# A change to a kernel

A Trainium2 kernel in Tile. Each change is traced through the code before it is run; then its result is given, and at the end why.

## The inputs

From the reference program:

~~~python
D_MODEL = 2048
BATCH = 1
SEQ = 256
DEPTH = 1
N_HEADS_A = 16
HEAD_DIM_A = 128
Q_RANK = 512
KV_RANK = 256
N_HEADS_IDX = 16
HEAD_DIM_IDX = 64
TOP_K_MAX = 256
Q_BLOCK = 128
N_BUCKETS = 32
MAX_DISTANCE = 128
SSM_EXPAND = 2
D_INNER = SSM_EXPAND * D_MODEL
SSM_HEAD_DIM = 64
N_HEADS_B = D_INNER // SSM_HEAD_DIM
SSM_GROUPS = 8
D_STATE = 128
CONV_WIDTH = 4
CHUNK = 128
D_XBC = D_INNER + 2 * SSM_GROUPS * D_STATE
D_FF = ((8 * D_MODEL // 3 + 255) // 256) * 256
IN_SPLITS = (Q_RANK, KV_RANK, HEAD_DIM_IDX, N_HEADS_IDX, D_INNER, D_XBC, N_HEADS_B, D_MODEL, D_MODEL)
D_IN_PROJ = sum(IN_SPLITS)
EPS = 1e-6
kernel_name = "hybrid_dsa_ssd_gated_block"
~~~

The reference program's inputs, by name, type and shape:

~~~text
x: float32 [1, 256, 2048]
c: float32 [1, 2048]
w_ada: float32 [1, 2048, 12288]
b_ada: float32 [1, 12288]
norm1_g: float32 [1, 2048]
w_in: float32 [1, 2048, 15248]
cq_norm_g: float32 [1, 512]
ckv_norm_g: float32 [1, 256]
kidx_norm_g: float32 [1, 64]
kidx_norm_b: float32 [1, 64]
w_uq: float32 [1, 512, 2048]
w_iq: float32 [1, 512, 1024]
w_uk: float32 [1, 256, 2048]
w_uv: float32 [1, 256, 2048]
rel_bias: float32 [32, 16]
conv_w: float32 [1, 4, 6144]
conv_b: float32 [1, 6144]
dt_bias: float32 [1, 64]
a_log: float32 [1, 64]
d_skip: float32 [1, 64]
ssm_norm_g: float32 [1, 4096]
w_proj_a: float32 [1, 2048, 2048]
w_proj_b: float32 [1, 4096, 2048]
w_out: float32 [1, 2048, 2048]
norm2_g: float32 [1, 2048]
w_gate: float32 [1, 2048, 5632]
w_up: float32 [1, 2048, 5632]
w_down: float32 [1, 5632, 2048]
final_g: float32 [2048]
~~~

## The kernel

This version passes the check below. Parts that the changes do not touch are left out, as marked.

~~~python
from collections import deque
from contextlib import ExitStack
import concourse.bass as bass
import concourse.tile as tile
from concourse import mybir
from concourse._compat import with_exitstack
from concourse.masks import make_identity
F32 = mybir.dt.float32
F32R = mybir.dt.float32r
AF = mybir.ActivationFunctionType
ALU = mybir.AluOpType
PSUM = bass.MemoryType.PSUM
DRAM = bass.MemoryType.DRAM
P = 128
NACC = 4
NSA = 5
LEAD1 = 8
LEAD = 5
AHEAD = 2
BG = (4, 8, 8, 24, 4)
SSD_LAG = 3
OUTC = ((0, 1), (1, 2), (2, 3), (3, 5), (12, 16), (5, 7), (7, 9), (9, 11), (11, 12))
PARTS = (4, 4, 4, 4)
NS = 40
L = 256
D = 2048
KT = D // P
NH = 16
FF = 5632
FT = FF // P
EPS = 1e-6
NEG = -1e30
LOW = -2e38
GONE = -3e38
C_C, C_N1, C_BADA, C_CQ, C_CKV, C_CW, C_CB, C_SSM, C_N2, C_FIN = 0, 16, 32, 128, 132, 134, 326, 374, 406, 422
NCOLS = 438
# ... lines 37 to 59 left out
):
    nc = tc.nc
    act, dve, pool, pe = nc.scalar, nc.vector, nc.gpsimd, nc.tensor
    def open_pool(stack, name, bufs=1, space=None):
        kw = {} if space is None else {"space": space}
        if name in ("pa1", "pa2", "pb1", "pb2", "pc", "pf"):
            kw["reuse_waits"] = "tile"
        return stack.enter_context(tc.tile_pool(name=name, bufs=bufs, **kw))
    cst = open_pool(ctx, "cst")
    wp = open_pool(ctx, "wp", 3)
    hp = open_pool(ctx, "hp")
    tmp = open_pool(ctx, "tmp", 2)
    psa = open_pool(ctx, "psa", NACC, PSUM)
    pss = open_pool(ctx, "pss", 8 - NACC, PSUM)
# ... lines 74 to 77 left out
    def ps_side(name):
        return pss.tile([P, 512], F32, tag="ps", name=name)
# ... lines 80 to 85 left out
    def load_to(n):
        while state["loaded"] < min(n, len(entries)):
# ... lines 88 to 91 left out
            elif LEAD1 <= e < 72 and e % 4 == 3:
                raw = px.tile([P, 2048], F32, tag="rawx", name=f"raw{e}")
            else:
                raw = wp.tile([P, 2048], F32, tag="raw", name=f"raw{e}")
# ... lines 96 to 99 left out
    def process_to(n):
        while state["done"] <= n:
            e = state["done"]
            load_to(max(LEAD1, e + (4 if e + 4 < 72 else 3)))
            entries[e][1](raws.pop(e))
            state["done"] += 1
    def advance():
        for _ in range(len(gens)):
            g = gens.popleft()
            try:
                next(g)
                gens.append(g)
            except StopIteration:
                pass
        if serial:
            try:
                next(serial[0])
            except StopIteration:
                serial.popleft()
    def drain():
        while gens or serial:
            advance()
    class Job:
        def __init__(self, src, fn, pre=None, ticks=1, tk=False, piece=2048):
            self.piece = piece
            self.fn, self.pre, self.ticks, self.tk = fn, pre, ticks, tk
            self.entry = len(entries)
            entries.append((src, self.split))
        def split(self, raw):
            self.wh = wp.tile([P, 16, P], F32R, tag="wh", name=f"wh{self.entry}")
            self.wl = wp.tile([P, 16, P], F32R, tag="wl", name=f"wl{self.entry}")
            whf = self.wh.rearrange("p a b -> p (a b)")
            wlf = self.wl.rearrange("p a b -> p (a b)")
            n = self.piece
            for c in range(0, 2048, n):
                o = slice(c, c + n)
                act.activation(whf[:, o], raw[:, o], AF.Copy)
                dve.tensor_tensor(wlf[:, o], raw[:, o], whf[:, o].bitcast(F32), op=ALU.subtract)
    jobs = []
    def flush():
        while deferred:
            deferred.popleft()[1]()
    def run_jobs():
        for i, job in enumerate(jobs):
            flush()
            process_to(jobs[min(i + AHEAD, len(jobs) - 1)].entry)
            if job.pre:
                job.pre()
            state["job"] = i
            job.fn(job.wh, job.wl)
            while deferred and deferred[0][0] < i:
                deferred.popleft()[1]()
            for _ in range(1 if job.tk else job.ticks):
                advance()
    def mm3(acc, wh, wl, rhs, first, last):
        if acc.shape[1] > L:
            pe.matmul(acc, wh, rhs, start=first, stop=last)
            pe.matmul(acc[:, :L], wl, rhs[:, :L], start=False, stop=last, skip_group_check=True)
            return
        pe.matmul(acc, wh, rhs[:, :L], start=first, stop=False)
        pe.matmul(acc, wh, rhs[:, L:], start=False, stop=False)
        pe.matmul(acc, wl, rhs[:, :L], start=False, stop=last)
    accs = {}
    def product_jobs(key, srcs, order, rhs, post, pre=None, ticks=1, pref=None, wide=False):
        count, seen = {}, {}
        for m, _ in order:
            count[m] = count.get(m, 0) + 1
        def body(part):
            def fn(wh, wl):
                for t, (m, k) in enumerate(part):
                    n = seen.get(m, 0)
                    if n == 0:
                        if pref:
                            pref(m)
                        while deferred and len(deferred) + len(accs) >= NACC:
                            deferred.popleft()[1]()
                        accs[key, m] = psa.tile([P, 512], F32, tag="acc", name=f"acc_{key}_{m}")
                        if not wide:
                            accs[key, m] = accs[key, m][:, :L]
                    acc = accs[key, m]
                    mm3(acc, wh[:, t], wl[:, t], rhs(k), n == 0, n == count[m] - 1)
                    if t < 15 and (t + 1) * ticks // 16 > t * ticks // 16:
                        advance()
                    seen[m] = n + 1
                    if n == count[m] - 1:
                        del accs[key, m]
                        deferred.append((state["job"], lambda m=m, acc=acc: post(m, acc)))
            return fn
        for g, src in enumerate(srcs):
            jobs.append(Job(src, body(order[16 * g : 16 * g + 16]), pre if g == 0 else None, ticks, True))
    def evac(acc, dst):
        lo = tmp.tile([P, L], F32, tag="ev", name="ev", bufs=3)
        act.activation(lo, acc[:, L:], AF.Copy)
        dve.tensor_tensor(dst, acc[:, :L], lo, op=ALU.add)
    def split_act(val, hl):
        act.activation(hl[:, :L], val, AF.Copy)
        dve.tensor_tensor(hl[:, L:], val, hl[:, :L].bitcast(F32), op=ALU.subtract)
    cc = cst.tile([P, NCOLS], F32, name="cc")
    nc.sync.dma_start(cc, cols)
    rw = mxp.tile([P, L], F32, name="rw")
    dsk = mxp.tile([P, 32], F32, name="dsk")
    ident = cst.tile([P, P], F32, name="ident")
    make_identity(nc, ident)
    ones = cst.tile([P, P], F32, name="ones")
    pool.memset(ones, 1.0)
    tri = mxp.tile([P, P], F32, name="tri")
    pool.affine_select(tri, ones, [[1, P]], ALU.is_ge, 0.0, base=0, channel_multiplier=-1)
    rb = cst.tile([32, 16], F32, name="rb")
    eps = cst.tile([P, 1], F32, name="eps")
    pool.memset(eps, EPS)
    cact = cst.tile([P, 16], F32, name="cact")
    a1 = cst.tile([P, 16], F32, name="a1")
    s1 = cst.tile([P, 16], F32, name="s1")
    mods = cst.tile([P, 4, 16], F32, name="mods")
    a2 = cst.tile([P, 16], F32, name="a2")
    dt = mxp.tile([P, 2, 64], F32, name="dt")
    acs = mxp.tile([P, 2, 64], F32, name="acs")
    dend = mxp.tile([P, 64], F32, name="dend")
    ctmp = cst.tile([P, 16], F32, name="ctmp")
    act.activation(ctmp, cc[:, C_C : C_C + 16], AF.Tanh, scale=0.5)
    dve.tensor_scalar(cact, cc[:, C_C : C_C + 16], 0.5, None, op0=ALU.mult)
    dve.scalar_tensor_tensor(cact, ctmp, 1.0, cact, op0=ALU.add, op1=ALU.mult)
    dve.tensor_scalar(cc[:, C_CW : C_CB + 48], cc[:, C_CW : C_CB + 48], 0.5, None, op0=ALU.mult)
    d_z = dr.tile([32, P, L], F32, name="d_z")
    d_sa = dr.tile([16, P, L], F32, name="d_sa")
    d_x1 = dr.tile([16, P, L], F32, name="d_x1")
    d_sga = dr.tile([16, P, L], F32, name="d_sga")
    d_sgb = dr.tile([16, P, L], F32, name="d_sgb")
    d_acs = dr.tile([64, L], F32, name="d_acs")
    d_rb = dr.tile([16, 384], F32, name="d_rb")
    d_tz = dr.tile([16, P, 384], F32, name="d_tz")
    def inv_rms(dst, ps, n):
        act.activation(dst, ps, AF.Sqrt, bias=eps[: dst.shape[0]], scale=1.0 / n)
        dve.reciprocal(dst, dst)
    def rms_cols(sums, n, name):
        ps = ps_side(name)
        for c in range(2):
            for i, s in enumerate(sums):
                pe.matmul(
                    ps[:, c : c + 1], s[:, c * P : c * P + P], ones[:, 0:1], start=(i == 0), stop=(i == len(sums) - 1)
                )
        r = tmp.tile([P, 2], F32, tag="rcol", name="rcol")
        inv_rms(r, ps[:, 0:2], n)
        return r
    def rms_all(r, name):
        ps = ps_side(name + "b")
        for c in range(2):
            pe.matmul(
                ps[:, c * P : c * P + P], r[:, c : c + 1].to_broadcast([P, P]), ident, start=True, stop=True
            )
        return ps[:, :L]
    def rms_rows(sums, n, name):
        return rms_all(rms_cols(sums, n, name), name)
    h = hp.tile([P, KT, 512], F32R, tag="h", name="h")
    A = {}
    sta, sts, st0 = ExitStack(), ExitStack(), ExitStack()
    pa = open_pool(sta, "pa")
    A["kv"] = pa.tile([P, 2, 512], F32R, name="kvs")
    A["cq"] = pa.tile([P, 4, 512], F32R, name="cqs")
    A["sc"] = pa.tile([P, 384], F32, name="sc")
    pS = open_pool(sts, "ps_part")
    part = pS.tile([P, NS, L], F32, name="part")
# ... lines 262 to 264 left out
    xs0 = p0.tile([P, KT, L], F32, name="xs0")
    for q in range(4):
        nc.sync.dma_start(xs0[:, 4 * q : 4 * q + 4], x[4 * q : 4 * q + 4].rearrange("k p t -> p k t"))
    def norm1():
        sqa = tmp.tile([P, L], F32, tag="zt", name="sqa")
        for k in range(KT):
            sq = tmp.tile([P, L], F32, tag="zv", name="sq") if k else sqa
            act.activation(sq, xs0[:, k], AF.Square)
            if k:
                dve.tensor_tensor(sqa, sqa, sq, op=ALU.add)
        act.activation(sqa, rms_rows([sqa], D, "n1"), AF.Copy)
        for k in range(KT):
            pool.tensor_tensor(xs0[:, k], xs0[:, k], sqa, op=ALU.mult)
    norm1()
    def ada1_entries(k0, n):
# ... lines 280 to 283 left out
        def fn_for(a, b):
            def fn(raw):
                if a == 0:
                    state["acc"] = p0.tile([P, 256 * max(PARTS)], F32, tag="aacc", name=f"aacc{k0}", bufs=2)
# ... lines 288 to 301 left out
        def finish(acc):
            ps = ps_side(f"ada{k0}")
            for b in range(2 * n):
                pe.matmul(ps[:, b : b + 1], acc[:, b * P : b * P + P], ones[:, 0:1], start=True, stop=True)
            sl = slice(k0, k0 + n)
            dve.tensor_tensor(s1[:, sl], ps[:, 0:n], cc[:, C_BADA + k0 : C_BADA + k0 + n], op=ALU.add)
            dve.tensor_tensor(a1[:, sl], ps[:, n : 2 * n], cc[:, C_BADA + 16 + k0 : C_BADA + 16 + k0 + n], op=ALU.add)
            dve.scalar_tensor_tensor(
                a1[:, sl], a1[:, sl], 1.0, cc[:, C_N1 + k0 : C_N1 + k0 + n], op0=ALU.add, op1=ALU.mult
            )
            for k in range(k0, k0 + n):
                x_, a_, s_ = xs0[:, k], a1[:, k : k + 1], s1[:, k : k + 1]
                act.activation(h[:, k, :L], x_, AF.Identity, scale=a_, bias=s_)
                dve.tensor_scalar(x_, x_, a_, s_, op0=ALU.mult, op1=ALU.add)
                dve.tensor_tensor(h[:, k, L:], x_, h[:, k, :L].bitcast(F32), op=ALU.subtract)
# ... lines 317 to 324 left out
    def ada2_entry(v, half, g):
        def fn(raw):
            if g == 0:
                state["acc2"] = bgp.tile([P, 1024], F32, tag="acc2", name=f"acc2_{v}_{half}")
# ... lines 329 to 336 left out
            if g == 7:
                ps = ps_side(f"ada2_{v}_{half}")
                for b in range(8):
                    pe.matmul(ps[:, b : b + 1], a[:, b * P : b * P + P], ones[:, 0:1], start=True, stop=True)
                o = C_BADA + 16 * (v + 2) + 8 * half
                s = slice(8 * half, 8 * half + 8)
                dve.tensor_tensor(mods[:, v, s], ps[:, 0:8], cc[:, o : o + 8], op=ALU.add)
                if v == 2:
                    o = C_N2 + 8 * half
                    dve.scalar_tensor_tensor(a2[:, s], mods[:, 2, s], 1.0, cc[:, o : o + 8], op0=ALU.add, op1=ALU.mult)
                if v in (0, 3):
                    dve.tensor_scalar(mods[:, v, s], mods[:, v, s], 0.5, None, op0=ALU.mult)
        entries.append((ada2[16 * v + 8 * half + g], fn))
    bg = deque()
    def add_bg(n=1):
        for _ in range(n):
            if bg:
                ada2_entry(*bg.popleft())
    hr = lambda k: h[:, k]
    def full(key, src, post, **kw):
        product_jobs(key, [src], [(0, k) for k in range(KT)], hr, lambda m, acc: post(acc), **kw)
    sta1, sta2 = ExitStack(), ExitStack()
    flatpart = part.rearrange("p a b -> p (a b)")
    slots = {"q": (0, 512), "k": (1024, 512), "v": (8704, 512), "t1": (3072, 512)}
    slots.update({"bm": (4096, 384), "lg": (5632, 384), "pT": (7168, 384)})
    turn = {}
    def att_tile(tag):
        a, n = slots[tag]
        i = turn[tag] = turn.get(tag, -1) + 1
        a += n * (i % (4 if n == 384 else 3 if tag == "v" else 2))
        return flatpart[:, a : a + n]
    def open_a1():
        p1 = A["t"] = open_pool(sta1, "pa1", 2)
        A["kT"] = p1.tile([P, L], F32, name="kT", bufs=1)
        A["wi"] = p1.tile([P, 2, 16], F32, name="wi", bufs=1)
        A["kd"], A["wi0"], A["lat"] = part[:, 0], part[:, 1], part[:, 2:8]
        A["qi"] = part[:, 16:24]
    def open_a2():
        drain()
        sta1.close()
        stx.close()
        A["t"] = open_pool(sta2, "pa2", 2)
        A["o"] = A["t"].tile([P, 16, 512], F32R, name="o", bufs=1)
    def bias_gen():
# ... lines 381 to 385 left out
        ps = ps_side("rb")
        pe.matmul(ps[:16, :384], rb, oh[:32], start=True, stop=True)
        act.activation(rs[:16], ps[:16, :384], AF.Copy)
        yield
        nc.sync.dma_start(d_rb, rs[:16])
# ... lines 391 to 397 left out
    def kd_gen():
# ... lines 399 to 403 left out
        tk = t.tile([P, 4, P], F32, tag="tk", name="tk", bufs=1)
        act.activation(tk.rearrange("p a b -> p (a b)"), ps, AF.Copy)
        yield
        dve.tensor_scalar(A["wi"], tk[:, 2:4, 0:16], 1.0 / 32, None, op0=ALU.mult)
        st = t.tile([P, 2, 6], F32, tag="st", name="st", bufs=1)
        mv = t.tile([P, 2, 2], F32, tag="mv", name="mv", bufs=1)
# ... lines 410 to 415 left out
        v = t.tile([P, 2, 64], F32, tag="spv", name="spv", bufs=1)
        e = t.tile([P, 2, 64], F32, tag="spe", name="spe", bufs=1)
        u = t.tile([P, 2, 64], F32, tag="spu", name="spu", bufs=1)
        w = t.tile([P, 2, 64], F32, tag="spw", name="spw", bufs=1)
# ... lines 420 to 422 left out
        dve.scalar_tensor_tensor(e, v, -1.0, v, op0=ALU.mult, op1=ALU.max)
        act.activation(e, e, AF.Exp, scale=-1.0)
        yield
        dve.tensor_scalar(u, e, 2.0, None, op0=ALU.add)
# ... lines 427 to 438 left out
        na = t.tile([P, 64], F32, tag="na", name="na", bufs=1)
        act.activation(na, rw[:, 192:256], AF.Exp)
        yield
        da = t.tile([P, 2, 64], F32, tag="da", name="da", bufs=1)
# ... lines 443 to 445 left out
        ps = ps_side("acs")
        pe.matmul(ps[:, 0:128], tri, fl(da), start=True, stop=True)
        pe.matmul(ps[:, 128:256], ones, fl(da), start=True, stop=True)
        ps2 = ps_side("acsT")
        for c in range(2):
            pe.matmul(ps2[:64, c * P : c * P + P], da[:, c], tri, start=True, stop=True)
        dve.tensor_copy(fl(acs), ps[:, 0:128])
        at = t.tile([64, L], F32, tag="at", name="at", bufs=1)
        act.activation(at, ps2[:64, :L], AF.Copy)
        yield
        nc.sync.dma_start(d_acs, at)
        dve.tensor_tensor(dend, ps[:, 128:192], acs[:, 0], op=ALU.subtract)
        act.activation(dend, dend, AF.Exp)
    def norm_gen():
        t = A["t"]
        lat = A["lat"]
        sq = t.tile([P, 6, L], F32, tag="lsq", name="lsq", bufs=1)
# ... lines 463 to 469 left out
        rr = t.tile([P, 2, L], F32, tag="lrr", name="lrr", bufs=1)
# ... lines 471 to 473 left out
        ri = t.tile([P, 2, 1], F32, tag="ri", name="ri", bufs=1)
        inv_rms(ri[:, :, 0], mv[:, :, 1], 1.0)
        yield
        for k in range(6):
            g = C_CKV + k if k < 2 else C_CQ + k - 2
            dst = A["kv"][:, k] if k < 2 else A["cq"][:, k - 2]
            dve.scalar_tensor_tensor(
                lat[:, k], lat[:, k], cc[:, g : g + 1], rr[:, 0 if k < 2 else 1], op0=ALU.mult, op1=ALU.mult
            )
            split_act(lat[:, k], dst)
            if k in (1, 3):
                yield
        kn = t.tile([P, 2, P], F32, tag="kn", name="kn", bufs=1)
# ... lines 487 to 495 left out
        for c in range(2):
            pe.transpose(ps[:, c * P : c * P + P], kn[:, c], ident)
        act.activation(A["kT"], ps[:, :L], AF.Copy)
    def index_gen():
        t = A["t"]
        sc, kT, wi = A["sc"], A["kT"], A["wi"]
        for hd in range(NH):
            q = A["qi"][(hd % 2) * 64 : (hd % 2) * 64 + 64, hd // 2]
            kk = kT[(hd % 2) * 64 : (hd % 2) * 64 + 64]
            ps = ps_side(f"ix{hd}")
            pe.matmul(ps[:, 0:128], q[:, 0:128], kk[:, 0:128], start=True, stop=True)
            pe.matmul(ps[:, 128:384], q[:, 128:256], kk, start=True, stop=True)
            rl = t.tile([P, 384], F32, tag="rl", name="rl")
            act.activation(rl, ps[:, :384], AF.Relu)
# ... lines 510 to 521 left out
        for r in range(8):
            for b, s in ((0, slice(0, 128)), (1, slice(128, 384))):
                m8 = t.tile([P, 8], F32, tag=f"m8{b}", name="m8")
# ... lines 525 to 531 left out
    def add_part(r, k0, n):
        def post(m, acc):
            v = part[:, m]
            if r == 0:
                act.activation(v, acc, AF.Copy)
                return
            if m % 2 == 0 and r < len(PARTS) - 1:
                lo = tmp.tile([P, L], F32, tag="zv", name="hi")
                act.activation(lo, acc, AF.Copy)
                pool.tensor_tensor(v, v, lo, op=ALU.add)
            else:
                dve.tensor_tensor(v, acc, v, op=ALU.add)
            if r < len(PARTS) - 1:
                return
            if m == 1:
                gens.append(kd_gen())
            elif m == 7:
                gens.append(norm_gen())
            elif m >= 8:
                act.activation(v, v, AF.Tanh, scale=0.5)
                if m % 4 == 3:
                    d, i = (d_sga, m - 11) if m < 24 else (d_sgb, m - 27)
                    nc.sync.dma_start(d[i : i + 4].rearrange("m p t -> p m t"), part[:, m - 3 : m + 1])
        return [(m, k) for m in range(NS) for k in range(k0, k0 + n)], post
    def add_parts():
        flat, k0 = [], 0
        starts, adas = [], []
        for r, n in enumerate(PARTS):
            order, post = add_part(r, k0, n)
            starts.append(len(flat))
            adas.append(ada1_entries(k0, n))
            flat += [(r, m, k, post, n) for m, k in order]
            k0 += n
        starts.append(len(flat))
        seen = {}
        def body(tiles):
            def fn(wh, wl):
                for t, (r, m, k, post, n) in enumerate(tiles):
                    c = seen.get((r, m), 0)
                    if c == 0:
                        while deferred and len(deferred) + len(accs) >= NSA:
                            deferred.popleft()[1]()
                        i = state["sacc"] = state.get("sacc", -1) + 1
                        if i % NSA < NACC:
                            accs[r, m] = psa.tile([P, 512], F32, tag="acc", name=f"acc_s{r}_{m}")[:, :L]
                        else:
                            accs[r, m] = pss.tile([P, 512], F32, tag="ps", name=f"acc_s{r}_{m}")[:, :L]
                    acc = accs[r, m]
                    mm3(acc, wh[:, t], wl[:, t], h[:, k], c == 0, c == n - 1)
                    seen[r, m] = c + 1
                    if c == n - 1:
                        del accs[r, m]
                        deferred.append((state["job"], lambda m=m, acc=acc, post=post: post(m, acc)))
            return fn
        entries.extend(adas[0])
        for g in range(len(flat) // 16):
            jobs.append(Job(w_s[g], body(flat[16 * g : 16 * g + 16])))
            for r in range(len(PARTS) - 1):
                a, b = (max(0, (starts[i] - 16) // 16) for i in (r, r + 1))
                if a <= g < b:
                    q = adas[r + 1]
                    entries.extend(q[len(q) * (g - a) // (b - a) : len(q) * (g - a + 1) // (b - a)])
    def add_iq():
        def post(m, acc):
            act.activation(A["qi"][:, m], acc, AF.Copy)
        product_jobs(
            "iq", [w_iq[0], w_iq[1]], [(m, k) for m in range(8) for k in range(4)], lambda k: A["cq"][:, k], post
        )
    def add_z(j, ticks=1):
        def post(acc):
            th = tmp.tile([P, L], F32, tag="zt", name="zt")
            act.activation(th, acc, AF.Tanh, scale=0.5)
            dve.scalar_tensor_tensor(th, th, 1.0, acc, op0=ALU.add, op1=ALU.mult)
            nc.sync.dma_start(d_z[j], th)
        full(f"z{j}", w_z[j], post, ticks=ticks)
    QS = 128.0 ** -0.5
    def head_gen(hd, q, k, v, t1):
        t = A["t"]
        o = A["o"][:, hd]
        i = hd % 2
        ps = ps_side(f"lg{hd}")
        pe.matmul(ps[:, 0:128], q[:, i, 0:128], k[:, i, 0:128], start=True, stop=True)
        pe.matmul(ps[:, 128:384], q[:, i, 128:256], k[:, i], start=True, stop=True)
        bm = att_tile("bm")
        sc = A["sc"]
        pool.tensor_tensor(bm[:, 0:128], t1[:, i, 128:256], sc[:, 0:128], op=ALU.add)
        pool.tensor_tensor(bm[:, 128:384], t1[:, i], sc[:, 128:384], op=ALU.add)
        yield
        lg = att_tile("lg")
        mx = t.tile([P, 4], F32, tag="mx", name="mx")
        for b, s in ((0, slice(0, 128)), (1, slice(128, 384))):
            dve.tensor_tensor_reduce(lg[:, s], ps[:, s], bm[:, s], 1.0, GONE, ALU.add, ALU.max, mx[:, b : b + 1])
        dve.tensor_scalar(mx[:, 0:2], mx[:, 0:2], -1.0, None, op0=ALU.mult)
        for b, s in ((0, slice(0, 128)), (1, slice(128, 384))):
            act.activation(lg[:, s], lg[:, s], AF.Exp, bias=mx[:, b : b + 1], accum_out=mx[:, 2 + b : 3 + b])
        yield
        dve.reciprocal(mx[:, 2:4], mx[:, 2:4])
        for b, s in ((0, slice(0, 128)), (1, slice(128, 384))):
            dve.tensor_scalar(lg[:, s], lg[:, s], mx[:, 2 + b : 3 + b], None, op0=ALU.mult)
        yield
        ps = ps_side(f"pT{hd}")
        for b in range(3):
            pe.transpose(ps[:, b * P : b * P + P], lg[:, b * P : b * P + P], ident)
        pT = att_tile("pT")
        act.activation(pT, ps[:, :384], AF.Copy)
        yield
        ps = ps_side(f"av{hd}")
        pe.matmul(ps[:, 0:128], v[:, 0, i * P : i * P + P], pT[:, 0:128], start=True, stop=True)
        pe.matmul(ps[:, 128:256], v[:, 0, i * P : i * P + P], pT[:, 128:256], start=True, stop=False)
        pe.matmul(ps[:, 128:256], v[:, 1, i * P : i * P + P], pT[:, 256:384], start=False, stop=True)
        yield
        split_act(ps[:, :L], o)
    def add_pair(j):
        def fn(wh, wl):
# ... lines 646 to 654 left out
            for i in range(2):
                if i:
                    acc = ps_side("acc_q")[:, :L]
                else:
                    acc = psa.tile([P, 512], F32, tag="acc", name="acc_q")[:, :L]
                for c in range(4):
                    mm3(acc, wh[:, 4 * i + c], wl[:, 4 * i + c], cq[:, c], c == 0, c == 3)
                act.activation(q[:, i], acc, AF.Copy, scale=QS)
            for i in range(2):
                if i:
                    acc = ps_side("acc_k")[:, :L]
                else:
                    acc = psa.tile([P, 512], F32, tag="acc", name="acc_k")[:, :L]
                for c in range(2):
                    mm3(acc, wh[:, 8 + 2 * i + c], wl[:, 8 + 2 * i + c], kv[:, c], c == 0, c == 1)
                act.activation(k[:, i], acc, AF.Copy)
            acc = psa.tile([P, 512], F32, tag="acc", name="acc_v")
            whv = wh.rearrange("p a b -> p (a b)")
            wlv = wl.rearrange("p a b -> p (a b)")
            for s in range(2):
                a = acc[:, s * L : s * L + L]
                for c in range(2):
# ... lines 677 to 682 left out
                    pe.matmul(a, klo, vh, start=False, stop=(c == 1))
            act.activation(v.rearrange("p a b -> p (a b)"), acc, AF.Copy)
            for i in range(2):
                gens.append(head_gen(2 * j + i, q, k, v, t1))
        jobs.append(Job(w_att[j], fn, ticks=0))
    def add_pa(m, pre=None):
        def post(_, acc):
            sa = tmp.tile([P, L], F32, tag="zt", name="sa")
            evac(acc, sa)
            dve.scalar_tensor_tensor(sa, A.pop(("sga", m)), 1.0, sa, op0=ALU.add, op1=ALU.mult)
            nc.sync.dma_start(d_sa[m], sa)
        def pref(_):
            sg = A["sga", m] = tmp.tile([P, L], F32, tag="zv", name="sgar")
            nc.sync.dma_start(sg, d_sga[m])
        product_jobs(f"pa{m}", [w_pa[m]], [(m, k) for k in range(KT)], lambda k: A["o"][:, k], post, pre=pre, pref=pref, wide=True)
    stb = ExitStack()
    stb2 = ExitStack()
    B = {}
    def open_b():
        drain()
        flush()
        sta2.close()
        sts.close()
        sta.close()
        B["p"] = open_pool(stb, "pb1")
        B["pb"] = B["p"].tile([P, 16, L], F32, name="pbacc")
        B["y"] = {}
        B["done"] = set()
        t = B["t"] = open_pool(stb2, "pb2")
        B["u"] = [t.tile([P, 3 + L], F32, name=f"u{i}") for i in range(2)]
        for u in B["u"]:
            pool.memset(u[:, 0:3], 0.0)
    def conv_post(g, i):
        j = 4 * g + i if i < 4 else (32 + g if i == 4 else 40 + g)
        def post(acc):
            t = B["t"]
            u = B["u"][i % 2]
            if i == 0:
                while len(serial) > 1:
                    advance()
                B["xc"] = t.tile([P, 4, L], F32, tag="xc", name="xc", bufs=2)
                B["bc"] = t.tile([P, 2, L], F32, tag="bc", name="bc", bufs=1)
                B["ar"] = t.tile([P, 8, L], F32, tag="ar", name="ar", bufs=1)
                nc.sync.dma_start(B["ar"], d_acs[8 * g : 8 * g + 8].partition_broadcast(P))
            act.activation(u[:, 3:], acc, AF.Copy)
            c = t.tile([P, L], F32, tag="cv", name="cv", bufs=2)
            th = t.tile([P, L], F32, tag="ct", name="ct", bufs=1)
            w = lambda k: cc[:, C_CW + 48 * k + j : C_CW + 48 * k + j + 1]
            act.activation(c, acc, AF.Identity, scale=w(3), bias=cc[:, C_CB + j : C_CB + j + 1])
            for k in range(3):
                dve.scalar_tensor_tensor(c, u[:, k : k + L], w(k), c, op0=ALU.mult, op1=ALU.add)
            act.activation(th, c, AF.Tanh)
            dst = B["xc"][:, i] if i < 4 else B["bc"][:, i - 4]
            dve.scalar_tensor_tensor(dst, th, 1.0, c, op0=ALU.add, op1=ALU.mult)
            if i == 5:
                serial.append(ssd_gen(g, B["xc"], B["bc"], B["ar"]))
        return post
    def ssd_gen(g, xc, bc, ar):
        for _ in range(SSD_LAG):
            yield
        t = B["t"]
        hs = slice(8 * g, 8 * g + 8)
        px = [ps_side("px0"), ps_side("px1")]
        for c in range(2):
            for j in range(4):
                pe.transpose(px[c][:, j * P : j * P + P], xc[:, j, c * P : c * P + P], ident)
        pcb = ps_side("pcb")
        for c in range(2):
            s = slice(c * P, c * P + P)
            pe.matmul(pcb[:, s], bc[:, 0, s], bc[:, 1, s], start=True, stop=True)
        pe.transpose(pcb[:, 256:384], bc[:, 0, 0:P], ident)
        cbm = t.tile([P, 2, P], F32, tag="cbm", name="cbm", bufs=1)
        bt = t.tile([P, P], F32, tag="bt", name="bt", bufs=1)
        xd = t.tile([P, 2, 512], F32, tag="xd", name="xd", bufs=1)
        cd = t.tile([P, 8, P], F32, tag="cd", name="cd", bufs=1)
        act.activation(cd, ar[:, :, 128:256], AF.Exp)
        yield
        dd = ar
        for i in range(8):
            for c in range(2):
                a = acs[:, c, 8 * g + i : 8 * g + i + 1]
                s = dd[:, i, c * P : c * P + P]
                act.activation(s, s, AF.Relu, bias=a, scale=-1.0)
        ddf = dd.rearrange("p a b -> p (a b)")
        act.activation(ddf, ddf, AF.Exp, scale=-1.0)
        yield
        for c in range(2):
# ... lines 770 to 775 left out
        dve.tensor_tensor(cbm, pcb[:, :L].rearrange("p (c t) -> p c t", c=2), tri[:, None, :].to_broadcast([P, 2, P]), op=ALU.mult)
        act.activation(bt, pcb[:, 256:384], AF.Copy)
        xe = t.tile([P, 512], F32, tag="xe", name="xe", bufs=1)
        pool.tensor_tensor(
# ... lines 780 to 790 left out
        pst = ps_side("pst")
        pe.matmul(pst, bt, xe, start=True, stop=True)
        st = t.tile([P, 512], F32, tag="xe", name="sta", bufs=1)
        act.activation(st, pst, AF.Copy)
        yield
        sqa = t.tile([P, L], F32, tag="ysqa", name="ysqa", bufs=1)
        def load_z(j):
            z = t.tile([P, L], F32, tag="zr", name="zr", bufs=2)
            nc.sync.dma_start(z, d_z[4 * g + j])
            return z
        def finish(j, py, z):
            y = xc[:, j]
            dve.scalar_tensor_tensor(y, y, dsk[:, 4 * g + j : 4 * g + j + 1], py[:, :L], op0=ALU.mult, op1=ALU.add)
            pool.tensor_tensor(y, y, z, op=ALU.mult)
            sq = sqa if j == 0 else tmp.tile([P, L], F32, tag="zt", name="ysq")
            act.activation(sq, y, AF.Square, scale=0.5)
            if j:
                pool.tensor_tensor(sqa, sqa, sq, op=ALU.add)
        prev = None
        for j in range(4):
            z = load_z(j)
            py = ps_side("py")
            for i in range(2):
                hd = 2 * j + i
                o = py[64 * i : 64 * i + 64]
                xs = slice(64 * hd, 64 * hd + 64)
                pe.matmul(o[:, 0:128], xd[:, 0, xs], dd[:, hd, 0:128], start=True, stop=True)
                pe.matmul(o[:, 128:256], xd[:, 1, xs], dd[:, hd, 128:256], start=True, stop=False)
                pe.matmul(o[:, 128:256], st[:, xs], cd[:, hd], start=False, stop=True)
            if prev:
                finish(*prev)
            prev = (j, py, z)
            yield
        finish(*prev)
        yield
        yield
        rc = rms_cols([sqa], 512, "yn")
        yield
        rr = rms_all(rc, "yn")
        yield
        y = B["y"][g] = B["p"].tile([P, 4, 512], F32R, tag="y", name="y", bufs=4)
        for j in range(4):
            v = xc[:, j]
            dve.scalar_tensor_tensor(
                v, v, ssm_half[:, 4 * g + j : 4 * g + j + 1], rr, op0=ALU.mult, op1=ALU.mult
            )
            split_act(v, y[:, j])
            if j == 1:
                yield
        B["done"].add(g)
    ssm_half = mxp.tile([P, 32], F32, name="ssm_half")
    dve.tensor_scalar(ssm_half, cc[:, C_SSM : C_SSM + 32], 0.5, None, op0=ALU.mult)
    def add_conv(g, i, pre=None):
        full(f"cv{g}_{i}", w_ssm[6 * g + i], conv_post(g, i), pre=pre, ticks=3)
    def add_pb(q, mp, pre=None, ticks=1):
        def post(m, acc):
            pb = B["pb"][:, m]
            if q == 0:
                act.activation(pb, acc, AF.Copy)
                return
            dve.tensor_tensor(pb, acc, pb, op=ALU.add)
            if q == 3:
                merge(m, pb)
        def rhs(k):
            g = 2 * q + k // 4
            while g not in B["done"]:
                advance()
            return B["y"][g][:, k % 4]
        order = [(2 * mp + m, k) for m in range(2) for k in range(8)]
        product_jobs(f"pb{q}_{mp}", [w_pb[8 * q + mp]], order, rhs, post, pre=pre, ticks=ticks, pref=merge_load if q == 3 else None)
    Cc = {}
    def open_c():
        drain()
        stb2.close()
        Cc["p"] = open_pool(stb, "pc")
        Cc["mg"] = Cc["p"].tile([P, 16, 512], F32R, name="mg")
        Cc["sgb"] = {}
    def merge_load(m):
        sg = tmp.tile([P, L], F32, tag="zv", name="sgr")
        sa = tmp.tile([P, L], F32, tag="zt", name="sar")
        nc.sync.dma_start(sg, d_sgb[m])
        nc.sync.dma_start(sa, d_sa[m])
        Cc["ld", m] = sg, sa
    def merge(m, pb):
        sg, sa = Cc.pop(("ld", m))
        dve.scalar_tensor_tensor(pb, sg, 1.0, pb, op0=ALU.add, op1=ALU.mult)
        pool.tensor_tensor(pb, pb, sa, op=ALU.add)
        split_act(pb, Cc["mg"][:, m])
        Cc["done"] = m
    def sum_squares(pool_, val, first, last, key):
        sq = tmp.tile([P, L], F32, tag="zv", name="sqs")
        act.activation(sq, val, AF.Square)
        if not last:
            act.activation(ctmp[:, 0:1], sq[:, 0:1], AF.Sqrt)
        if last:
            key["last"] = sq
        elif first:
            key["acc"] = pool_.tile([P, L], F32, tag="ssq", name="ssq") if pool_ else key["x2"][:, 16]
            pool.tensor_copy(key["acc"], sq)
        else:
            pool.tensor_tensor(key["acc"], key["acc"], sq, op=ALU.add)
    def add_out(m):
        def rhs(k):
            if k > Cc["done"]:
                flush()
            return Cc["mg"][:, k]
        def pref(_):
            if m == 0:
                Cc["x1"] = B["pb"]
            nc.sync.dma_start(Cc["x1"][:, m], x[m])
        def post(_, acc):
            x1 = Cc["x1"][:, m]
            dve.scalar_tensor_tensor(x1, acc[:, L:], mods[:, 0, m : m + 1], x1, op0=ALU.mult, op1=ALU.add)
            dve.scalar_tensor_tensor(x1, acc[:, :L], mods[:, 0, m : m + 1], x1, op0=ALU.mult, op1=ALU.add)
            nc.sync.dma_start(d_x1[m], x1)
            sum_squares(Cc["p"], x1, m == 0, m == 15, Cc)
        product_jobs(f"out{m}", [w_out[m]], [(m, k) for k in range(KT)], rhs, post, pref=pref, wide=True)
    Fd = {}
    stf = ExitStack()
    def norm2():
# ... lines 911 to 913 left out
        h2 = Fd["h2"] = hp.tile([P, KT, 512], F32R, tag="h", name="h2")
        for k in range(KT):
            val = Cc["x1"][:, k]
            dve.scalar_tensor_tensor(val, val, a2[:, k : k + 1], r, op0=ALU.mult, op1=ALU.mult)
            act.activation(h2[:, k, :L], val, AF.Identity, bias=mods[:, 1, k : k + 1])
            dve.scalar_tensor_tensor(
                h2[:, k, L:], val, mods[:, 1, k : k + 1], h2[:, k, :L].bitcast(F32), op0=ALU.add, op1=ALU.subtract
# ... lines 921 to 924 left out
        Fd["act"] = Fd["p"].tile([P, FT, 512], F32R, name="ffact")
    NK = 3
    def gu_post(m, acc):
        i = m // 2
        if m % 2 == 0:
            g = Fd["g"] = tmp.tile([P, L], F32, tag="zv", name="gv")
            th = tmp.tile([P, L], F32, tag="ev", name="th", bufs=3)
            evac(acc, g)
            act.activation(th, g, AF.Tanh, scale=0.5)
            dve.scalar_tensor_tensor(g, th, 1.0, g, op0=ALU.add, op1=ALU.mult)
            return
        g = Fd["g"]
        u = tmp.tile([P, L], F32, tag="zt", name="uv")
        evac(acc, u)
        dve.tensor_tensor(u, u, g, op=ALU.mult)
        split_act(u, Fd["act"][:, i])
    def add_gu_first():
        order = [(m, k) for k in range(KT) for m in range(2 * NK)]
        def body(tiles):
            def fn(wh, wl):
                for t, (m, k) in enumerate(tiles):
                    if k == 0:
                        kw = dict(tag="acc") if m < NACC else dict(tag="ps")
                        accs["g", m] = (psa if m < NACC else pss).tile([P, 512], F32, name=f"acc_g{m}", **kw)
                    mm3(accs["g", m], wh[:, t], wl[:, t], Fd["h2"][:, k], k == 0, k == KT - 1)
                    if k == KT - 1:
                        acc = accs.pop(("g", m))
                        deferred.append((state["job"], lambda m=m, acc=acc: gu_post(m, acc)))
            return fn
        for g in range(2 * NK):
            jobs.append(Job(w_gu[g], body(order[16 * g : 16 * g + 16]), norm2 if g == 0 else None, piece=512 if g == 2 else 2048))
    def add_gu(i):
        product_jobs(
            f"gu{i}", [w_gu[2 * i], w_gu[2 * i + 1]], [(2 * i + m, k) for m in range(2) for k in range(KT)],
            lambda k: Fd["h2"][:, k], gu_post, wide=True,
        )
    def add_down():
        def pref(m):
            if m == 0:
                Fd["x2"] = hp.tile([P, 32, L], F32, tag="h", name="x2")
            nc.sync.dma_start(Fd["x2"][:, m], d_x1[m])
        def post(m, acc):
            x2 = Fd["x2"][:, m]
            dve.scalar_tensor_tensor(x2, acc[:, L:], mods[:, 3, m : m + 1], x2, op0=ALU.mult, op1=ALU.add)
            dve.scalar_tensor_tensor(x2, acc[:, :L], mods[:, 3, m : m + 1], x2, op0=ALU.mult, op1=ALU.add)
            sum_squares(None, x2, m == 0, m == 15, Fd)
            act.activation(x2, x2, AF.Copy, scale=cc[:, C_FIN + m : C_FIN + m + 1])
        product_jobs(
            "dn", [w_dn[g] for g in range(44)], [(m, k) for m in range(16) for k in range(FT)],
            lambda k: Fd["act"][:, k], post, pref=pref, wide=True,
        )
    bg_last = deque((3, half, g) for half in range(2) for g in range(8))
    bg.extend((v, half, g) for v in (0, 2, 1) for half in range(2) for g in range(8))
    zs = iter(range(32))
    add_parts()
    add_iq()
    class Spread:
        def __init__(self, jobs_, n):
            self.jobs, self.n, self.i = jobs_, n, 0
        def __call__(self):
            a, b = self.n * self.i // self.jobs, self.n * (self.i + 1) // self.jobs
            add_bg(b - a)
            self.i += 1
    sp = Spread(8, BG[0])
    for i in range(8):
        add_z(next(zs))
        sp()
    first_pair = len(jobs)
    sp = Spread(20, BG[1])
    for j in range(8):
        add_pair(j)
        sp()
        add_z(next(zs), ticks=2)
        sp()
    for _ in range(4):
        add_z(next(zs))
        sp()
    sp = Spread(16, BG[2])
    for m in range(16):
        add_pa(m, pre=drain if m == 0 else None)
        sp()
    pbs = iter([(q, mp) for q in range(4) for mp in range(8)])
    nz = 20
    sp = Spread(48, BG[3])
    for g in range(8):
        for i in range(6):
            add_conv(g, i, pre=open_b if g == 0 and i == 0 else None)
            sp()
            if i % 2:
                if g < 4 and nz < 32:
                    add_z(next(zs))
                    nz += 1
                elif g >= 4:
                    add_pb(*next(pbs))
        if g >= 4:
            add_pb(*next(pbs))
    sp = Spread(16, BG[4])
    for q, mp in pbs:
        add_pb(q, mp, pre=open_c if (q, mp) == (3, 0) else None, ticks=2 if q == 2 else 1)
        sp()
    for m in range(16):
        add_out(m)
        if m < 15:
            n = len(bg)
            add_bg(-(-n // (15 - m)))
    bg.extend(bg_last)
    add_gu_first()
    for i in range(NK, FT):
        add_gu(i)
        if i >= 8:
            add_bg()
    add_down()
    def hook(job, fn):
        old = job.pre
        def pre():
            if old:
                old()
            fn()
        job.pre = pre
    hook(jobs[28], lambda: gens.append(bias_gen()))
    hook(jobs[NS], lambda: (flush(), drain()))
    hook(jobs[NS + 2], lambda: (flush(), gens.append(index_gen())))
    hook(jobs[first_pair], open_a2)
    run_jobs()
    flush()
    drain()
    rp = rms_rows([Fd["acc"], Fd["last"]], D, "nf")
    r = Fd["x2"][:, 17]
    act.activation(r, rp, AF.Copy)
    for i, (a, b) in enumerate(OUTC):
        eng = pool if b == 16 else dve
# ... lines 1056 to 1059 left out
def _pack(inputs):
# ... lines 1061 to 1064 left out
    def tiles(w):
        k, m = w.shape
        return w.reshape(k // P, P, m // P, P).transpose(2, 1, 0, 3).reshape(m // P, P, -1)
# ... lines 1068 to 1114 left out
    arr["w_s"] = np.concatenate(flat).reshape(NS, 16, P, P).transpose(0, 2, 1, 3).reshape(NS, P, 2048)
    arr["w_z"] = tiles(parts["z"])
    arr["w_iq"] = one("w_iq").reshape(4, P, 2, 4, P).transpose(2, 1, 3, 0, 4).reshape(2, P, 2048)
    uq = one("w_uq").reshape(4, P, 8, 2, P).transpose(2, 1, 3, 0, 4).reshape(8, P, 1024)
# ... lines 1119 to 1122 left out
    xbc = tiles(parts["xbc"])
    order = [j for g in range(8) for j in (4 * g, 4 * g + 1, 4 * g + 2, 4 * g + 3, 32 + g, 40 + g)]
    arr["w_ssm"] = xbc[order]
    arr["w_pb"] = one("w_proj_b").reshape(4, 8, P, 8, 2, P).transpose(0, 3, 2, 4, 1, 5).reshape(32, P, 2048)
    arr["w_out"] = tiles(one("w_out"))
    g, u = tiles(one("w_gate")), tiles(one("w_up"))
# ... lines 1129 to 1135 left out
_INS = [
    "x", "cols", "rows", "dskip", "relb", "onehot", "ada1", "ada2", "w_s", "w_z", "w_iq", "w_att",
    "w_pa", "w_ssm", "w_pb", "w_out", "w_gu", "w_dn",
]
def kernel(**inputs):
# ... lines 1141 to 1146 left out
    for name in _INS:
        a = packed[name]
        arrays[f"in_{name}_dram"] = a
        args.append(nc.dram_tensor(f"in_{name}_dram", a.shape, mybir.dt.from_np(a.dtype), kind="ExternalInput").ap())
    args.append(nc.dram_tensor("out_0_dram", (16, P, L), F32, kind="ExternalOutput").ap())
# ... lines 1152 to 1157 left out
~~~

## The check

Each version is built for the chip and then run in the instruction-level simulator with its race detector on. The run must end, and the outputs must be finite and agree with the reference within bounds. A version can fail by a data race, a semaphore race, a deadlock, NaN or inf, wrong values, a read of memory that it has not written, or a refusal by the build. The simulator fills memory that was never written with NaN and refuses most reads of bytes that still belong to an earlier tile. Tile gives a tile its slot at its first write; tiles of one tag take their slots in the order in which the code first writes them, while other ready work may be reordered; a deadlock over slots is found when the kernel is built.

## Change 1, to the kernel above

~~~diff
--- before.py
+++ after.py
@@ -599,11 +599,13 @@
         )
     def add_z(j, ticks=1):
         def post(acc):
+            v = tmp.tile([P, L], F32, tag="zv", name="zs")
+            evac(acc, v)
             th = tmp.tile([P, L], F32, tag="zt", name="zt")
-            act.activation(th, acc, AF.Tanh, scale=0.5)
-            dve.scalar_tensor_tensor(th, th, 1.0, acc, op0=ALU.add, op1=ALU.mult)
+            act.activation(th, v, AF.Tanh, scale=0.5)
+            dve.scalar_tensor_tensor(th, th, 1.0, v, op0=ALU.add, op1=ALU.mult)
             nc.sync.dma_start(d_z[j], th)
-        full(f"z{j}", w_z[j], post, ticks=ticks)
+        full(f"z{j}", w_z[j], post, ticks=ticks, wide=True)
     QS = 128.0 ** -0.5
     def head_gen(hd, q, k, v, t1):
         t = A["t"]
@@ -724,11 +726,11 @@
                 B["bc"] = t.tile([P, 2, L], F32, tag="bc", name="bc", bufs=1)
                 B["ar"] = t.tile([P, 8, L], F32, tag="ar", name="ar", bufs=1)
                 nc.sync.dma_start(B["ar"], d_acs[8 * g : 8 * g + 8].partition_broadcast(P))
-            act.activation(u[:, 3:], acc, AF.Copy)
+            evac(acc, u[:, 3:])
             c = t.tile([P, L], F32, tag="cv", name="cv", bufs=2)
             th = t.tile([P, L], F32, tag="ct", name="ct", bufs=1)
             w = lambda k: cc[:, C_CW + 48 * k + j : C_CW + 48 * k + j + 1]
-            act.activation(c, acc, AF.Identity, scale=w(3), bias=cc[:, C_CB + j : C_CB + j + 1])
+            act.activation(c, u[:, 3:], AF.Identity, scale=w(3), bias=cc[:, C_CB + j : C_CB + j + 1])
             for k in range(3):
                 dve.scalar_tensor_tensor(c, u[:, k : k + L], w(k), c, op0=ALU.mult, op1=ALU.add)
             act.activation(th, c, AF.Tanh)
@@ -841,23 +843,28 @@
     ssm_half = mxp.tile([P, 32], F32, name="ssm_half")
     dve.tensor_scalar(ssm_half, cc[:, C_SSM : C_SSM + 32], 0.5, None, op0=ALU.mult)
     def add_conv(g, i, pre=None):
-        full(f"cv{g}_{i}", w_ssm[6 * g + i], conv_post(g, i), pre=pre, ticks=3)
+        full(f"cv{g}_{i}", w_ssm[6 * g + i], conv_post(g, i), pre=pre, ticks=3, wide=True)
     def add_pb(q, mp, pre=None, ticks=1):
         def post(m, acc):
             pb = B["pb"][:, m]
             if q == 0:
-                act.activation(pb, acc, AF.Copy)
+                evac(acc, pb)
                 return
-            dve.tensor_tensor(pb, acc, pb, op=ALU.add)
-            if q == 3:
-                merge(m, pb)
+            lo = tmp.tile([P, L], F32, tag="ev", name="ev", bufs=3)
+            act.activation(lo, acc[:, L:], AF.Copy)
+            dve.tensor_tensor(pb, acc[:, :L], pb, op=ALU.add)
+            dve.tensor_tensor(pb, pb, lo, op=ALU.add)
+            merge(m, pb)
         def rhs(k):
-            g = 2 * q + k // 4
+            g = 4 * q + k // 4
             while g not in B["done"]:
                 advance()
             return B["y"][g][:, k % 4]
-        order = [(2 * mp + m, k) for m in range(2) for k in range(8)]
-        product_jobs(f"pb{q}_{mp}", [w_pb[8 * q + mp]], order, rhs, post, pre=pre, ticks=ticks, pref=merge_load if q == 3 else None)
+        order = [(2 * mp + m, 8 * c + k) for c in range(2) for m in range(2) for k in range(8)]
+        srcs = [w_pb[8 * (2 * q + c) + mp] for c in range(2)]
+        product_jobs(
+            f"pb{q}_{mp}", srcs, order, rhs, post, pre=pre, ticks=ticks, pref=merge_load if q else None, wide=True
+        )
     Cc = {}
     def open_c():
         drain()
@@ -1003,24 +1010,21 @@
     for m in range(16):
         add_pa(m, pre=drain if m == 0 else None)
         sp()
-    pbs = iter([(q, mp) for q in range(4) for mp in range(8)])
-    nz = 20
+    pbs = iter([(q, mp) for q in range(2) for mp in range(8)])
+    z_after = {(g, i) for g in range(4) for i in (1, 3, 5)} - {(1, 5), (3, 5)} | {(4, 1), (4, 3)}
+    pb_after = {(4, 5), (5, 2), (5, 5), (6, 2), (6, 5), (7, 1), (7, 3), (7, 5)}
     sp = Spread(48, BG[3])
     for g in range(8):
         for i in range(6):
             add_conv(g, i, pre=open_b if g == 0 and i == 0 else None)
             sp()
-            if i % 2:
-                if g < 4 and nz < 32:
-                    add_z(next(zs))
-                    nz += 1
-                elif g >= 4:
-                    add_pb(*next(pbs))
-        if g >= 4:
-            add_pb(*next(pbs))
-    sp = Spread(16, BG[4])
+            if (g, i) in z_after:
+                add_z(next(zs))
+            if (g, i) in pb_after:
+                add_pb(*next(pbs))
+    sp = Spread(8, BG[4])
     for q, mp in pbs:
-        add_pb(q, mp, pre=open_c if (q, mp) == (3, 0) else None, ticks=2 if q == 2 else 1)
+        add_pb(q, mp, pre=open_c if mp == 0 else None)
         sp()
     for m in range(16):
         add_out(m)
~~~

### Trace

1. The diff, hunk by hunk.
 - `add_z`: the accumulator becomes `[P,512]`; a new `zv` tile `v` is filled by `evac`, which takes an `ev` tile (3 slots). `th` is computed from `v`.
 - `conv_post`: `evac(acc, u[:, 3:])` replaces the ScalarE copy, and `c` is started from `u[:, 3:]`.
 - `add_conv`: `wide=True`.
 - `add_pb`: a product spans two weight tiles (`srcs` of length 2) and 16 k values. `rhs` maps to `g = 4 * q + k // 4`. The post for q = 1 evacuates both halves and merges. Tags touched are `acc`, `ev`, `zv`, `zt` and `y`.
 - Job order: q runs over 2 values; `z_after` and `pb_after` place the z and pb jobs; `open_c` moves to q = 1, mp = 0.

2. The wide product. `mm3` with 512 columns issues `pe.matmul(acc, wh, rhs, start=True)` and then `wl` onto `acc[:, :L]` with `start=False`. The first write covers the bank and clears its written-bits; the second adds to set bits. 512 fp32 is 2 KiB, exactly one bank, as the Trainium skill's PSUM page allows. `hr(k)` is `h[:, k]`, 512 wide, and `B["y"][g][:, k % 4]` is 512 wide. Does the post take both halves? `evac` copies `acc[:, L:]` on ScalarE and adds `acc[:, :L]` on VectorE, with one PSUM input in each instruction. All operands are legal, so this closes.

3. `add_z`. `v` is written by `evac` before `Tanh` reads it, and `th` is written before `scalar_tensor_tensor` reads it. `zv` has 2 slots, and `v` dies inside its post. Closed.

4. `conv_post`. `u[:, 3:]` is fully written by `evac` (256 columns) before the `Identity` reads it, and columns 0 to 2 come from the memset in `open_b`. One property matters later: the accumulator is freed once `u` is written. `u` has two fixed tiles, `cv` has 2 slots and `ct` has 1.

5. Indices of `add_pb`. `order` is c = 0: m = 0 (k 0–7), m = 1 (k 0–7); c = 1: m = 0 (k 8–15), m = 1 (k 8–15). It has 32 entries, 16 per source. Source c is `w_pb[8 * (2q + c) + mp]`; with q = 1, mp = 7, c = 1 it is 31, the last of 32. Group 4q + k//4 for k = 8c..8c+7 gives 4q + 2c and 4q + 2c + 1, which equals the old 2q' with q' = 2q + c. The values agree. `count` is 16 per m, so the post fires after k = 15.

6. Job counts. `z_after` has 12 − 2 + 2 = 12 pairs, and 20 z products came before, so all 32 are used. `pb_after` has 8 pairs, which are (q = 0, mp 0..7); the remaining 8 are q = 1. `open_c` therefore runs at (1, 0). `merge_load` takes two `zv` and two `zt` per mp; a later load waits only for earlier merges, and the matmuls do not read those tiles. Closed.

7. Lifetime of `y`. `B["y"][g] = B["p"].tile(..., tag="y", bufs=4)` is unchanged. Groups 0–3 take four slots. `y[4]` is first written by `split_act(v, y[:, j])` in `ssd_gen(4)` and needs the slot of `y[0]`. Who reads `y[0]` last? With q = 0 each mp reads groups 0–3, and the last q = 0 product, mp = 7, is placed after conv (7, 5). So `y[4]` cannot get a slot before the matmuls of pb (0, 7).

8. The same count in the passing code. There q = 0 read groups 0 and 1 only and its 8 jobs were: four in g = 4 and four in g = 5, the last right after conv (5, 5). `y[4]` could be written before anything of g = 6 was needed. Slots of groups 2 and 3 were freed by q = 1, in g = 6 and 7, and `y[6]`, `y[7]` waited for them with no later group behind. The change moves the release of `y[0]` from the end of g = 5 to the end of g = 7.

9. Does anything before pb (0, 7) need `y[4]` to be written? `split_act(v, y[:, j])` reads `v = xc[:, j]`, so `xc` of g = 4 is held until `y[4]` is written. `xc` has `bufs=2`: g = 4 and g = 5 hold both slots (g = 5 also waits, for `y[1]`). Conv (6, 0) writes `dst = B["xc"][:, 0]`, the first write of the third tile, and needs the slot of g = 4. It waits for pb (0, 7). The trace order is fixed: each conv job advances 3 times, 18 in g = 5 alone, and at (6, 0) `while len(serial) > 1` finishes `ssd_gen(4)` if needed, so its `y` write is in the code well before.

10. Can reordering let pb (0, 7) run with the convs of g = 6 stalled? Resources, in code order:
 - (6, 0): `u0`, one `cv`, the only `ct` (`th`); its final write to `xc` waits, so `cv` and `ct` stay held.
 - (6, 1): `u1`, second `cv`; `Tanh` needs `ct`, held. Stalled.
 - (6, 2): `u0` is rewritten, accumulator freed; `c` has no `cv` slot. Stalled, so `u0` stays unread.
 - (6, 3): the same with `u1`.
 - (6, 4): `lo` takes an `ev` slot, but the add into `u0` waits for the unread data of (6, 2). Its accumulator stays held.
 - (6, 5): the same with `u1`; second accumulator, second `ev`.
 - pb (0, 4), after (6, 5): two accumulators, drained into `pb` through the third `ev` slot.
 - (7, 0): third accumulator, third `ev`, waits on `u0`.
 - (7, 1): fourth accumulator; no `ev` slot left.
 `psa` has `NACC = 4` slots, all held now.

11. pb (0, 5), after (7, 1), needs two `acc` tiles; none comes free, and tags fill in code order, so pb (0, 6) and (0, 7) cannot pass it. The loop is: pb (0, 7) waits for `acc`; the `acc` of (6, 4) waits for `u0`; `u0` waits for `cv`; `cv` waits for `xc`; `xc` of g = 4 waits for `y[4]`; `y[4]` waits for pb (0, 7).

12. Could a host-side step break it? `rhs` for q = 0 finds groups 0–3 in `B["done"]`, so no Python loop spins; the code is emitted, and the cycle is in the slots. The left-out lines of `ssd_gen` (770–775, 780–790) do not alter the `y` tile's `bufs=4` or the `xc` request in `conv_post`.

13. Weighing. Values, shapes and written-bits are consistent. The slot cycle of step 11 exists in every order that respects slot order within a tag, and slot allocation meets it at build, before any run. The forecast is a deadlock over the `y` and `xc` slots.

Verdict before the run: it deadlocks (chance of passing: 6 in 100).

### Result

The version deadlocked.

~~~text
DeadlockException: Deadlock detected!
Tile sgr_11142 (needed by I-11144, InstDMACopy from kernel.py::878) is waiting for a slot of tag 'zv' of pool 'tmp' (bufs=2); all of that tag's slots are held by sgr_11036, sgr_11057.
Tile y_9406 (needed by I-9408, InstActivation from kernel.py::195) is waiting for a slot of tag 'y' (without tag= or offset=, a tile's tag is its name) of pool 'pb1' (bufs=4); all of that tag's slots are held by y_7139, y_7685, y_8269, y_8816.
Tile xc_9663 (needed by I-9677, InstTensorScalarPtr from kernel.py::738) is waiting for a slot of tag 'xc' (without tag= or offset=, a tile's tag is its name) of pool 'pb2' (bufs=2); all of that tag's slots are held by xc_8397, xc_9053.
Tile ct_9734 (needed by I-9739, InstActivation from kernel.py::736) is waiting for a slot of tag 'ct' (without tag= or offset=, a tile's tag is its name) of pool 'pb2' (bufs=1); all of that tag's slots are held by ct_9671.
Tile cv_9819 (needed by I-9821, InstActivation from kernel.py::733) is waiting for a slot of tag 'cv' (without tag= or offset=, a tile's tag is its name) of pool 'pb2' (bufs=2); all of that tag's slots are held by cv_9670, cv_9733.
Tile ar_10286 (needed by I-10287, InstDMACopy from kernel.py::728) is waiting for a slot of tag 'ar' (without tag= or offset=, a tile's tag is its name) of pool 'pb2' (bufs=1); all of that tag's slots are held by ar_9665.
Tile zr_10491 (needed by I-10492, InstDMACopy from kernel.py::801) is waiting for a slot of tag 'zr' (without tag= or offset=, a tile's tag is its name) of pool 'pb2' (bufs=2); all of that tag's slots are held by zr_10403, zr_10450.
Tile acc_pb0_5_10_10368 (needed by I-10369, InstMatmult from kernel.py::156) is waiting for a slot of tag 'acc' of pool 'psa' (bufs=4); all of that tag's slots are held by acc_cv6_4_0_10014, acc_cv6_5_0_10077, acc_cv7_0_0_10215, acc_cv7_1_0_10305.
[cut]
~~~

## Trying a fix

Steps 7 to 11 found it: y_9406 waits while y_7139, y_7685, y_8269 and y_8816 hold all four slots, xc_9663 behind xc_8397 and xc_9053, and acc_pb0_5_10_10368 behind four conv accumulators. All q = 0 jobs must precede conv (6, 0); earlier placement adds no SBUF.

~~~diff
--- before.py
+++ after.py
@@ -1013,5 +1013,5 @@
     pbs = iter([(q, mp) for q in range(2) for mp in range(8)])
     z_after = {(g, i) for g in range(4) for i in (1, 3, 5)} - {(1, 5), (3, 5)} | {(4, 1), (4, 3)}
-    pb_after = {(4, 5), (5, 2), (5, 5), (6, 2), (6, 5), (7, 1), (7, 3), (7, 5)}
+    pb_after = {(4, 4), (4, 5)} | {(5, i) for i in range(6)}
     sp = Spread(48, BG[3])
     for g in range(8):
~~~

The set still has eight pairs, and pb (0, 7) now directly follows conv (5, 5), so groups 0 to 3 release their slots before conv (6, 0) needs `xc`. At (4, 4) `rhs` may advance `ssd_gen(3)`, already queued, and `y[3]` takes the fourth slot. The job before pb (1, 0) becomes conv (7, 5), but `flush` precedes `open_c` and its `drain`. No tile grows; a hidden fault in the wide path is the remaining risk. Chance of passing: 88 in 100.

The patched version passed the check.

The run confirms that releasing `y` before conv (6, 0) breaks the ring; it was not made on a chip. The patch cures the fault and keeps the wide products, but gives up the pb jobs among the convs of g = 6 and 7. "All q = 0 jobs must precede conv (6, 0)" is too strict: by step 10, conv (6, 0) frees its accumulator, so a job right behind it is not shown to stall. Six `y` slots might also serve, if SBUF has room.

## Why change 1 failed

The rule that decides the case is stated under The check: tiles of one tag are first written in code order, so a product waiting for `acc` cannot be passed by a later one of its tag. In the passing kernel q = 0 reads groups 0 and 1 only, and its eight jobs end right after the convs of g = 5, so `y` of g = 4 can get its slot without waiting for any conv of g = 6.

The trace in hindsight. Steps 7 to 11 decided it, and the `acc` holders predicted in step 10 are those of the message. Step 12 rests partly on left-out lines of `ssd_gen`; the message bears it out. The `sgr` line fits the same ring: q = 1 loads wait for merges that cannot come. The value checks of steps 2 and 5 could not be tested by the first build, which gave no program; the patched version keeps those lines and passed, which agrees with them.

To carry over. When a change makes a product read more groups of a tag with few slots, or moves its last reader later, find the jobs that free the tag's slots and check that at least one of them does not itself wait, through data or through slots that fill in code order, for the tile that waits for a slot. An earlier job may need that tile and stall, as long as the freeing job can still run.
